# A change to a kernel

A Trainium2 kernel in Tile. Each change is traced through the code before it is run; then its result is given, and at the end why.

## The inputs

From the reference program:

~~~python
D_MODEL = 1024
BATCH = 1
SEQ = 512
DEPTH = 2
D_MIX = D_MODEL
N_MIXERS = 4
G_WIDTH = D_MIX // N_MIXERS
HEAD_DIM = 64
N_GROUP_HEADS = G_WIDTH // HEAD_DIM
D_FF = 2816
RMS_EPS = 1e-6
POOL_WINDOWS = (2, 4, 8, 16)
POOL_CH = G_WIDTH // len(POOL_WINDOWS)
RWKV_HEADS = N_GROUP_HEADS
RWKV_N = HEAD_DIM
RWKV_W_RANK = 64
RWKV_A_RANK = 32
RWKV_G_RANK = 64
RWKV_SIZES = (G_WIDTH, G_WIDTH, G_WIDTH, RWKV_W_RANK, RWKV_A_RANK, RWKV_G_RANK)
RWKV_COLS = sum(RWKV_SIZES)
RWKV_LN_EPS = 64e-5
NSA_HEADS = N_GROUP_HEADS
NSA_CMP_LEN = 32
NSA_CMP_STRIDE = 16
NSA_CMP_HIDDEN = 128
NSA_SEL_BLOCK = 64
NSA_TOP_N = 16
NSA_WINDOW = 512
NSA_QBLK = 64
NSA_FORCE_BONUS = 1e4
NSA_NEG = -1e9
NSA_SIZES = (G_WIDTH,) + (HEAD_DIM,) * 6 + (3 * NSA_HEADS,)
NSA_COLS = sum(NSA_SIZES)
CONV_WIDTH = 3
CONV_COLS = 3 * G_WIDTH
P_SIZES = (G_WIDTH, RWKV_COLS, NSA_COLS, CONV_COLS)
P_TOTAL = sum(P_SIZES)
kernel_name = "hybrid_parallel_heads_block"
~~~

The reference program's inputs, by name, type and shape:

~~~text
x: float32 [1, 512, 1024]
ffn1_norm: float32 [2, 1024]
ffn1_w_gate: float32 [2, 1024, 2816]
ffn1_w_up: float32 [2, 1024, 2816]
ffn1_w_down: float32 [2, 2816, 1024]
mix_norm: float32 [2, 1024]
w_in: float32 [2, 1024, 2604]
pool_w: float32 [2, 4, 64, 64]
pool_scale: float32 [2, 256]
rwkv_mu: float32 [2, 928]
rwkv_w0: float32 [2, 256]
rwkv_w_up: float32 [2, 64, 256]
rwkv_a0: float32 [2, 256]
rwkv_a_up: float32 [2, 32, 256]
rwkv_g_up: float32 [2, 64, 256]
rwkv_k_k: float32 [2, 256]
rwkv_k_a: float32 [2, 256]
rwkv_r_k: float32 [2, 4, 64]
rwkv_ln_w: float32 [2, 256]
rwkv_ln_b: float32 [2, 256]
nsa_q_norm: float32 [2, 64]
nsa_k_norm: float32 [2, 3, 64]
nsa_cmp_pos: float32 [2, 32, 64]
nsa_cmp_k_w1: float32 [2, 2048, 128]
nsa_cmp_k_w2: float32 [2, 128, 64]
nsa_cmp_v_w1: float32 [2, 2048, 128]
nsa_cmp_v_w2: float32 [2, 128, 64]
conv_w: float32 [2, 3, 256]
w_out: float32 [2, 1024, 1024]
ffn2_norm: float32 [2, 1024]
ffn2_w_gate: float32 [2, 1024, 2816]
ffn2_w_up: float32 [2, 1024, 2816]
ffn2_w_down: float32 [2, 2816, 1024]
~~~

## The kernel

This version passes the check below. Parts that the changes do not touch are left out, as marked.

~~~python
import math
from contextlib import ExitStack
import numpy as np
import concourse.bass as bass
import concourse.tile as tile
from concourse import mybir
from concourse._compat import with_exitstack
F32 = mybir.dt.float32
F32R = mybir.dt.float32r
I32 = mybir.dt.int32
AF = mybir.ActivationFunctionType
ALU = mybir.AluOpType
AX = mybir.AxisListType
PSUM = bass.MemoryType.PSUM
P = 128
DEPTH = 2
D = 1024
S = 512
FF = 2816
NF = FF // P
NFH = NF // 2
NCH = D // P
HD = 64
C = 64
NC = S // C
NEG = -1e9
RMS_EPS = 1e-6
LN_EPS = 64e-5
DECAY = math.exp(-0.5)
GELU_A = 0.044715
GELU_B = math.sqrt(2.0 / math.pi)
SHIFTED = ["L0", "L1", "k0", "r0", "v0", "k1", "r1", "v1"]
NAMES = "L0 L1 k0 r0 v0 KV k1 r1 v1 KS q0 q1 VS a0 a1 c0 u0 b0 c1 u1 b1".split()
NT = len(NAMES)
def _layout(entries):
    off, pos = {}, 0
    for name, width in entries:
        off[name] = (pos, width)
        pos += width
    return off, pos
CST, NCST = _layout([
# ... lines 42 to 44 left out
VEC, NVEC = _layout([
# ... lines 46 to 48 left out
MAT, NMAT = _layout([("wg", 256), ("aup", 256), ("pw", 256), ("w2k", 128), ("w2v", 64)])
def _constants():
    c = np.zeros((P, NCST), np.float32)
    def put(name, a):
        o, w = CST[name]
        c[:, o:o + w] = np.asarray(a, np.float32).reshape(P, w)
# ... lines 55 to 81 left out
    put("sl", np.broadcast_to(np.tile(slopes, 4)[None], (P, 16)))
    return c
class Net:
    PRI = (0, 0, 300, 2000, 3000)
    def __init__(self, ctx, tc):
        self.ctx, self.tc, self.nc = ctx, tc, tc.nc
        pool = lambda name, bufs, **kw: ctx.enter_context(tc.tile_pool(name=name, bufs=bufs, **kw))
        self.cst = pool("cst", 1)
        self.vp = pool("vp", 2)
        self.hp = pool("hp", 1)
# ... lines 92 to 95 left out
        self.ps = pool("ps", 1, space=PSUM)
        self.dr = pool("dr", 1, space=bass.MemoryType.DRAM)
        self.n = 0
    def nm(self, s):
        self.n += 1
        return f"{s}_{self.n}"
    def psum(self, tag, bufs):
        return self.ps.tile([P, 512], F32, tag=tag, name=self.nm(tag), bufs=bufs)
    def pd(self):
        return self.psum("d", 2)
    def pr(self):
        return self.psum("r", 2)
    def pn(self):
        return self.psum("n", 2)
    def tmp(self):
        return self.tp.tile([P, 520], F32, tag="t", name=self.nm("t"))
    def small(self, n, tag, dt=F32, bufs=2):
        return self.sm.tile([P, n], dt, tag=tag, name=self.nm(tag), bufs=bufs)
    def constants(self, cst):
        t = self.cst.tile([P, NCST], F32, tag="cst", name="cst")
        self.nc.sync.dma_start(t, cst)
        self.c = {k: t[:, o:o + w] for k, (o, w) in CST.items()}
        self.ident = self.c["ident"]
    def zeros(self):
        zero = self.tmp()
        self.nc.gpsimd.memset(zero, 0.0)
        self.adram = self.dr.tile([P, 1040], F32, tag="a", name="adram")
        self.tdram = self.dr.tile([2, P, 1040], F32, tag="t", name="tdram")
        for k in range(2):
            for q in range(2):
                self.nc.sync.dma_start(self.tdram[k, 64 * q:64 * q + 64].rearrange("b (s w) -> (b s) w", w=520), zero)
    def vectors(self, vec):
        nc = self.nc
        v = self.vp.tile([P, NVEC], F32, tag="vec", name=self.nm("vec"))
        nc.sync.dma_start(v, vec)
        self.v = {k: v[:, o:o + w] for k, (o, w) in VEC.items()}
    def derive(self, mat):
        nc = self.nc
        m = self.vp.tile([P, NMAT], F32, tag="mat", name=self.nm("mat"), bufs=1)
        nc.sync.dma_start(m, mat)
        d = self.vp.tile([P, 24], F32, tag="der", name=self.nm("der"))
        self.m = {k: m[:, o:o + w] for k, (o, w) in MAT.items()}
        self.om = d[:, 0:8]
        nc.vector.tensor_scalar(self.om, self.v["mu"], -1.0, 1.0, ALU.mult, ALU.add)
# ... lines 140 to 158 left out
        for _ in range(3):
# ... lines 160 to 162 left out
    def wload(self, src, n):
        w = self.wst.tile([P, 2048], F32, tag="w", name=self.nm("w"))
        self.nc.sync.dma_start(w[:, :n], src)
        return w
    def split(self, w, n):
        hi = self.wsp.tile([P, 1024], F32R, tag="wh", name=self.nm("wh"))
        lo = self.wsp.tile([P, 1024], F32R, tag="wl", name=self.nm("wl"))
        self.cut(hi[:, :n], lo[:, :n], w)
        return hi, lo
    def cut(self, hi, lo, w):
        self.nc.scalar.copy(hi, w)
        self.nc.vector.tensor_sub(lo, w, hi.bitcast(F32))
    def mm3(self, ps, wh, wl, xh, xl, n, first=True, last=True, order=None):
        for i, k in enumerate(order or range(n)):
            sl = slice(k * P, (k + 1) * P)
            self.nc.tensor.matmul(ps, wh[:, sl], xh[:, k], start=(first and i == 0), stop=False)
            self.nc.tensor.matmul(ps, wh[:, sl], xl[:, k], start=False, stop=False)
            self.nc.tensor.matmul(ps, wl[:, sl], xh[:, k], start=False, stop=(last and i == n - 1))
    def feed(self, c, g, h, square=True):
        nc = self.nc
        x = self.x[:, c]
        nc.scalar.activation(h[0][:, c], x, AF.Copy, scale=g[:, c:c + 1])
        nc.vector.scalar_tensor_tensor(h[1][:, c], x, g[:, c:c + 1], h[0][:, c].bitcast(F32), ALU.mult, ALU.subtract)
        if square:
            self.square(c)
    def square(self, c):
        nc = self.nc
        x = self.x[:, c]
        if c == 0:
            nc.scalar.activation(self.sq, x, AF.Square)
            return
        t = self.tmp()[:, :S]
        nc.scalar.activation(t, x, AF.Square)
        (nc.vector if c % 2 else nc.gpsimd).tensor_add(self.sq, self.sq, t)
    def htiles(self, pool):
        return [pool.tile([P, NCH, S], F32R, tag=t, name=self.nm(t)) for t in ("hh", "hl")]
    def stats(self):
        nc = self.nc
        st = self.psum("c", 1)
        for i in range(4):
            nc.tensor.matmul(st[:, i:i + 1], self.sq[:, i * P:(i + 1) * P], self.c["ones"], start=True, stop=True)
        v = self.small(4, "nv")
        nc.vector.tensor_scalar(v, st[:, 0:4], 1.0 / D, RMS_EPS, ALU.mult, ALU.add)
        y = self.small(4, "ny")
        self.rsqrt(v, y, [P, 4])
        self.inv = y
    def spread(self):
        nc = self.nc
        y = self.inv
        bc = self.psum("o", 1)
        for i in range(4):
            nc.tensor.transpose(bc[:, i * P:(i + 1) * P], y[:, i:i + 1].to_broadcast([P, P]), self.ident)
        self.rs = self.vp.tile([P, S], F32, tag="rs", name=self.nm("rs"), bufs=1)
        nc.scalar.copy(self.rs, bc)
    def gateup(self, wgu, ff):
        if self.pre:
            ws, self.pre = self.pre, None
            return ws
        w = self.wload(wgu[:, ff], 2048)
        return [self.split(w[:, o:o + 1024], 1024) for o in (0, 1024)]
    def act(self, ah, al, pg, pu):
        nc = self.nc
        t = self.tmp()[:, :S]
        nc.vector.tensor_mul(t, pg, self.rs)
        th = self.tmp()[:, :S]
        nc.scalar.activation(th, t, AF.Tanh, scale=0.5)
        nc.vector.scalar_tensor_tensor(th, th, 1.0, t, ALU.add, ALU.mult)
        nc.vector.tensor_mul(th, th, pu)
        nc.scalar.copy(ah, th)
        nc.gpsimd.tensor_sub(al, th, ah.bitcast(F32))
    def ffn(self, h, wgu, wd, g, spill):
        nc = self.nc
        nh = None
        with self.tc.tile_pool(name=self.nm("ap"), bufs=1) as ap:
            for half in range(2):
                ah = ap.tile([P, NFH, S], F32R, tag="ah", name=self.nm("ah"))
                al = ap.tile([P, NFH, S], F32R, tag="al", name=self.nm("al"))
# ... lines 240 to 279 left out
    def mix(self, h, win, wout, cmpk, cmpv, g):
# ... lines 281 to 283 left out
        def tilep(i):
# ... lines 285 to 297 left out
            else:
# ... lines 299 to 302 left out
                self.mp = self.mes.enter_context(self.tc.tile_pool(name=self.nm("mp"), bufs=1))
# ... lines 304 to 309 left out
        hp = self.hes.enter_context(self.tc.tile_pool(name=self.nm("h2"), bufs=1))
# ... lines 311 to 323 left out
    def open_x(self):
        self.xes = ExitStack()
        xp = self.xes.enter_context(self.tc.tile_pool(name=self.nm("xp"), bufs=1))
        self.sq = xp.tile([P, S], F32, tag="sq", name=self.nm("sq"))
        xp.tile([P, 72], F32, tag="gap", name=self.nm("gap"))
        self.x = xp.tile([P, NCH, S], F32, tag="x", name=self.nm("x"))
    def mt(self, name, shape, dt=F32, bufs=None):
        kw = {} if bufs is None else {"bufs": bufs}
        return self.mp.tile(shape, dt, tag=name, name=self.nm(name), **kw)
    def homes(self):
        self.L0 = self.mt("L0", [P, S])
        self.uring()
        for n in ("cblk0", "cblk1", "q0", "q1"):
            self.mt(n, [P, S])
        self.mt("T32", [P, 256], bufs=2)
    def yt(self, c):
        t = self.mt({0: "cblk0", 1: "cblk1", 6: "q0", 7: "q1"}[c], [P, S])
        self.y[c] = t
        return t
    def mixers(self, tilep, cmpk, cmpv):
# ... lines 344 to 348 left out
        PR = self.PRI
        raw = {}
        st = {}
        def at(off, fn, *a):
            save = self.tc.cur_priority
            self.tc.cur_priority = p0 + off
            r = fn(*a)
            self.tc.cur_priority = save
            return r
        def take(i, ps):
            n = NAMES[i]
            if n in SHIFTED:
                sh[n] = self.shift(ps, i)
            else:
                t = self.ring() if n in ("VS", "KV") else self.mt(n, [P, S])
                nc.vector.tensor_mul(t, ps, self.rs)
                raw[n] = t
            if "L0" in sh and "L1" in sh and "rw" not in st:
                st["rw"] = Rwkv(self, sh)
            for j in range(2):
                if all(n in sh for n in ("L0", "L1", f"k{j}", f"r{j}", f"v{j}")) and j not in st:
                    st[j] = 1
                    st["rw"].prep(j)
            if n == "KV":
                st["cmp"] = self.compress(self.cmp_blocks(raw[n]), cmpk, cmpv)
            if all(n in raw for n in ("KV", "q0", "q1", "KS", "VS")) and "L1" in sh and "u" not in st:
                st["u"] = at(PR[1], self.nsa, raw, sh["L1"], st["cmp"]) if PR[1] else self.nsa(raw, sh["L1"], st["cmp"])
        first = [tilep(i) for i in range(2)]
        for i in range(2):
            take(i, first[i])
        for i in range(2, 13):
            take(i, tilep(i))
        rw = st["rw"]
        units = st["u"]
        at(PR[0], rw.solve)
        late = self.conv(1, tilep, 18)
        def filler():
            for j in range(2):
                self.pool(j, tilep(13 + j))
            for piece in self.conv(0, tilep, 15):
                piece()
        at(PR[4], filler)
        def chain(g):
            for _ in rw.chain(g):
                pass
            rw.out(g)
        for k, _ in enumerate(units):
            if k in (1, 3, 5):
                at(PR[4] + 10 * k, late[k // 2])
            if k == 5:
                self.yh = self.hp.tile([P, NCH, S], F32R, tag="hh", name=self.nm("yh"))
                self.yl = self.hp.tile([P, NCH, S], F32R, tag="hl", name=self.nm("yl"))
        at(PR[2], chain, 0)
        at(PR[2] + 200, chain, 1)
        for c in (0, 1, 6, 7, 4, 5):
            at(PR[4] + 100, self.put, c, slice(0, S), self.y[c])
        self.tc.cur_priority = p0 + 10000
    def put(self, c, sl, src):
        self.nc.scalar.copy(self.yh[:, c, sl], src)
        self.nc.vector.tensor_sub(self.yl[:, c, sl], src, self.yh[:, c, sl].bitcast(F32))
    def ring(self):
        return self.mt("s", [P, S], bufs=7)
    def rring(self):
        return self.mt("s", [P, S], F32R, bufs=7)
    def uring(self):
        return self.mt("u", [P, 16 + S], bufs=3)
    def shift(self, ps, i):
        nc = self.nc
        name = NAMES[i]
        mi = SHIFTED.index(name)
        p = self.tmp()[:, :S]
        nc.vector.tensor_mul(p, ps, self.rs)
        m = self.tmp()
        nc.gpsimd.memset(m[:, 0:1], 0.0)
        nc.scalar.activation(m[:, 1:S + 1], p, AF.Copy, scale=self.v["mu"][:, mi:mi + 1])
        if name[0] == "L":
            t = self.L0 if name == "L0" else self.mt(name, [P, S])
        else:
            if name[0] == "v":
                vt = self.mt(name, [P, C + S])
                t = vt[:, C:]
                if name == "v0":
                    self.v0 = vt
                    nc.gpsimd.memset(vt[:, 0:C], 0.0)
            else:
                t = self.mt("kr", [P, S], bufs=4)
        nc.vector.scalar_tensor_tensor(t, p, self.om[:, mi:mi + 1], m[:, 0:S], ALU.mult, ALU.add)
        return t
    def headnorm(self, sqs, eps, psum, tmp):
        nc = self.nc
        rows = 2 * len(sqs)
        pst = psum()
        for k, sq in enumerate(sqs):
            for i in range(4):
                o = rows * i + 2 * k
                nc.tensor.matmul(pst[:, o:o + 2], sq[:, i * P:(i + 1) * P], self.c["bd"][:, 0:P:HD],
                                 start=True, stop=True)
        v = self.small(4 * rows, f"hv{rows}")
        y = self.small(4 * rows, f"hy{rows}")
        if eps is None:
            nc.vector.tensor_scalar(v, pst[:, 0:4 * rows], 1e-24, None, ALU.max)
        else:
            nc.vector.tensor_scalar(v, pst[:, 0:4 * rows], 1.0 / HD, eps, ALU.mult, ALU.add)
        self.rsqrt(v, y, [P, 4 * rows])
        y3 = y.rearrange("p (i r) -> p i r", r=rows)
        for k in range(len(sqs)):
            w = tmp()[:, :S]
            nc.scalar.copy(w.rearrange("p (i a b) -> p i a b", i=4, b=HD),
                           y3[:, :, 2 * k:2 * k + 2].unsqueeze(3).to_broadcast([P, 4, 2, HD]))
            b = psum()
            for i in range(4):
                nc.tensor.transpose(b[:, i * P:(i + 1) * P], w[:, i * P:(i + 1) * P], self.ident)
            yield b
    def nsa(self, raw, L1, cmp):
        nc = self.nc
        v, c = self.v, self.c
        Q = [raw["q0"], raw["q1"]]
        KS, VS = raw["KS"], raw["VS"]
        VT = self.mt("VT", [P, 2, 4, P], F32R)
        pv = self.pn()
        for i in range(4):
            nc.tensor.transpose(pv[:, i * P:(i + 1) * P], VS[:, i * P:(i + 1) * P], self.ident)
        for br in range(2):
            src = pv.rearrange("p (i d) -> p i d", i=4)[:, :, 64 * br:64 * br + 64]
# ... lines 473 to 483 left out
        for br, hs in enumerate(halves):
# ... lines 485 to 495 left out
        pg = self.pn()
# ... lines 497 to 506 left out
        def at(fn, *a):
            nonlocal p1
            save, self.tc.cur_priority = self.tc.cur_priority, p1
            r = fn(*a)
            p1, self.tc.cur_priority = self.tc.cur_priority, save
            return r
# ... lines 513 to 568 left out
        def run():
            yt = self.mt("T16", [P, 2, S])
            self.y[4], self.y[5] = yt[:, 0], yt[:, 1]
            prev = None
            for u in units:
                sc = at(scores, *u)
                if prev is not None:
                    at(values, *prev)
                prev = (sc, *u)
                yield
            at(values, *prev)
# ... lines 580 to 630 left out
        pk = self.pn()
# ... lines 632 to 657 left out
    def compressed(self, Q, kbd, vc, gh):
# ... lines 659 to 666 left out
        E = self.mt("KS", [P, S]).rearrange("p (i h n) -> p i h n", i=4, h=4)
        ef = E.rearrange("p i h n -> p (i h n)")
        e3 = E.rearrange("p i h n -> p (i h) n")
        bc = lambda a: a.unsqueeze(2).to_broadcast([P, 16, 32])
# ... lines 671 to 685 left out
    def conv(self, j, tilep, i):
# ... lines 687 to 689 left out
        def gate():
            pc = tilep(i)
            st["c"] = self.uring()[:, :S]
            nc.vector.tensor_mul(st["c"], pc, self.rs)
            nc.gpsimd.tensor_mul(st["c"], st["c"], self.rs)
        def taps():
            pu = tilep(i + 1)
            z = self.uring()[:, :S + 2]
            nc.gpsimd.memset(z[:, 0:2], 0.0)
            nc.vector.tensor_mul(z[:, 2:], st["c"], pu)
            t = self.yt(6 + j)
            nc.scalar.activation(t, z[:, 0:S], AF.Copy, scale=cw[:, j:j + 1])
            for w in (1, 2):
                nc.vector.scalar_tensor_tensor(t, z[:, w:w + S], cw[:, 2 * w + j:2 * w + j + 1], t, ALU.mult, ALU.add)
            nc.gpsimd.tensor_mul(t, t, self.rs)
        def close():
            pb = tilep(i + 2)
            nc.vector.tensor_mul(self.y[6 + j], self.y[6 + j], pb)
        return [gate, taps, close]
    def pool(self, j, pa):
        nc = self.nc
        u = self.uring()
        nc.gpsimd.memset(u[:, 0:16], 0.0)
        nc.vector.tensor_mul(u[:, 16:], pa, self.rs)
        a = self.uring()
        b = self.uring()
        add = nc.gpsimd.tensor_add
        add(a[:, 1:], u[:, 1:], u[:, :-1])
        nc.gpsimd.memset(a[:, 0:1], 0.0)
        if j == 1:
            nc.gpsimd.memset(b[:, 0:2], 0.0)
            add(b[:, 2:], a[:, 2:], a[:, :-2])
            nc.gpsimd.memset(a[:, 0:4], 0.0)
            add(a[:, 4:], b[:, 4:], b[:, :-4])
        sh = 2 if j == 0 else 8
        nc.gpsimd.tensor_copy(b[0:64, 16:], a[0:64, 16:])
        add(b[64:, 16:], a[64:, 16:], a[64:, 16 - sh:S + 16 - sh])
        tot = b[:, 16:]
        fix = self.c["pfix"][:, j * 16:(j + 1) * 16]
        nc.vector.tensor_mul(a[:, 0:16], tot[:, 0:16], fix)
        nc.vector.scalar_tensor_tensor(tot, tot, self.c["pinv"][:, j:j + 1], u[:, 16:], ALU.mult, ALU.subtract)
        nc.vector.tensor_sub(tot[:, 0:16], a[:, 0:16], u[:, 16:32])
        pp = self.pn()
        nc.tensor.matmul(pp, self.m["pw"][:, j * P:(j + 1) * P], tot, start=True, stop=True)
        nc.scalar.activation(self.yt(j), pp, AF.Copy, scale=self.v["ps"][:, j:j + 1])
class Rwkv:
    def __init__(self, net, sh):
        self.net, self.sh = net, sh
        nc = net.nc
        self.T0 = sh["L0"]
        nc.scalar.activation(self.T0, self.T0, AF.Tanh, scale=net.c["sc"])
        nc.vector.tensor_scalar(self.T0[64:], self.T0[64:], 0.5, 0.5, ALU.mult, ALU.add)
        self.sav = net.mt("sav", [P, NC, 2, 2, HD])
        self.KR, self.AK, self.W, self.bv = [], [], [], []
        self.Hb = []
        for i in range(5):
            h = net.mt(f"H{i}", [P, 2, P])
            nc.gpsimd.memset(h, 0.0)
            self.Hb.append(h)
    def prep(self, j):
        net = self.net
        nc, v, c, sh, sav = net.nc, net.v, net.c, self.sh, self.sav
        js = slice(j * P, (j + 1) * P)
        k, r, vv = sh[f"k{j}"], sh[f"r{j}"], sh[f"v{j}"]
        psw = net.pr()
        nc.tensor.matmul(psw, net.m["wg"][0:64, js], self.T0[0:64], start=True, stop=True)
        lw = net.tmp()[:, :S]
        nc.scalar.activation(lw, psw, AF.Tanh, bias=net.hw0[:, j:j + 1], scale=0.5)
        nc.vector.tensor_scalar(lw, lw, -0.5 * DECAY, -0.5 * DECAY, ALU.mult, ALU.add)
        psa = net.pr()
        nc.tensor.matmul(psa, net.m["aup"][0:32, js], sh["L1"][0:32], start=True, stop=True)
        tha = net.tmp()[:, :S]
        nc.scalar.activation(tha, psa, AF.Tanh, bias=net.ha0[:, j:j + 1], scale=0.5)
        cs = net.tmp()[:, :S]
        nc.vector.tensor_tensor_scan(cs, c["rmask"], lw, 0.0, ALU.mult, ALU.add)
        E = net.tmp()[:, :NC * (C + 1)].rearrange("p (a b) -> p a b", b=C + 1)
        nc.gpsimd.memset(E[:, :, 0:1], 1.0)
        nc.scalar.activation(E[:, :, 1:], cs.rearrange("p (a b) -> p a b", b=C), AF.Exp)
        Em = net.tmp()[:, :S].rearrange("p (a b) -> p a b", b=C)
        nc.scalar.activation(Em, cs.rearrange("p (a b) -> p a b", b=C), AF.Exp, scale=-1.0)
        w = net.mt(f"W{j}", [P, NC])
        nc.gpsimd.tensor_copy(w, E[:, :, C])
        self.W.append(w)
        sq = net.tmp()[:, :S]
        nc.scalar.activation(sq, k, AF.Square, scale=v["kk"][:, j:j + 1])
        rb = next(net.headnorm([sq], None, net.pr, net.tmp))
        kk = net.tmp()[:, :S]
        nc.vector.scalar_tensor_tensor(kk, k, v["kk"][:, j:j + 1], rb, ALU.mult, ALU.mult)
        kr = net.mt(f"KR{j}", [P, NC, 2, C])
        r3 = lambda a: a.rearrange("p (a b) -> p a b", b=C)
        nc.vector.tensor_mul(kr[:, :, 0], r3(kk), E[:, :, 0:C])
        nc.vector.tensor_mul(kr[:, :, 1], r3(r), E[:, :, 1:])
        ak = net.mt(f"AK{j}", [P, NC, 2, C])
        nc.vector.scalar_tensor_tensor(kk, tha, 1.0, kk, ALU.add, ALU.mult)
        nc.vector.scalar_tensor_tensor(ak[:, :, j], r3(kk), -0.5, Em, ALU.mult, ALU.mult)
        nc.vector.tensor_scalar(tha, tha, net.hka[:, j:j + 1], net.oka[:, j:j + 1], ALU.mult, ALU.add)
        nc.vector.tensor_mul(tha, tha, k)
        nc.vector.tensor_mul(ak[:, :, 1 - j], r3(tha), Em)
        nc.vector.scalar_tensor_tensor(tha, tha, v["rk"][:, j:j + 1], r, ALU.mult, ALU.mult)
        for g in range(2):
            pv = net.pr()
            for cc in range(4):
                ch = 4 * g + cc
                if j == 0:
                    nc.tensor.transpose(pv[:, cc * P:(cc + 1) * P], net.v0[:, ch * C:(ch + 2) * C], net.ident)
                else:
                    nc.tensor.transpose(pv[0:64, cc * P:(cc + 1) * P], vv[:, ch * C:(ch + 1) * C], net.ident)
            hs = slice(64 * (1 - j), 64 * (2 - j))
            nc.scalar.copy(sav[hs, 4 * g:4 * g + 4, j].rearrange("p a b d -> p a (b d)"),
                           pv[hs].rearrange("p (a b) -> p a b", b=P))
        pb = net.pr()
        nc.tensor.matmul(pb, c["bd"], tha, start=True, stop=True)
        nc.vector.tensor_mul(vv, vv, pb)
        self.bv.append(vv)
        self.KR.append(kr)
        self.AK.append(ak)
    def chain(self, g):
        net = self.net
        nc, sav, KR, W = net.nc, self.sav, self.KR, self.W
        M, T64 = self.M, self.T64
        for cc in range(4):
            ch = 4 * g + cc
            H = self.Hb[ch % 5]
            pr = net.psum("c", 1)
            for j in range(2):
                a, b = slice(64 * j, 64 * j + 64), slice(64 * (1 - j), 64 * (2 - j))
                if ch > 0:
                    nc.tensor.matmul(pr[a, 0:P], KR[j][:, ch, 0], H[:, j], start=True, stop=False)
                for hp in range(2):
                    o = pr[a, hp * 64:hp * 64 + 64]
                    nc.tensor.matmul(o, M[b, j, hp, ch, 0], sav[b, ch, j, hp], start=(ch == 0),
                                     stop=(ch == 0 or hp == 1))
            R = net.mt("R", [P, P], bufs=2)
            nc.scalar.copy(R, pr[:, :P])
            pa = net.psum("c", 1)
            for j in range(2):
                a = slice(64 * j, 64 * j + 64)
                for hp in range(2):
                    hs = slice(64 * hp, 64 * hp + 64)
                    nc.tensor.matmul(pa[a, hs], T64[a, hp, ch], R[a, hs], start=True, stop=True)
            nc.scalar.copy(sav[0:64, ch, 0].rearrange("p b d -> p (b d)"), pa[0:64, :P])
            nc.vector.tensor_copy(sav[64:, ch, 1].rearrange("p b d -> p (b d)"), pa[64:, :P])
            if ch == NC - 1:
                yield
                return
            phs = net.psum("c", 1)
            for j in range(2):
                for hp in range(2):
                    hs = slice(64 * hp, 64 * hp + 64)
                    nc.tensor.matmul(phs[hs, j * 64:j * 64 + 64],
                                     self.AK[j][:, ch].rearrange("p a b -> p (a b)")[:, hs], sav[:, ch, j, hp],
                                     start=True, stop=True)
            Hn = self.Hb[(ch + 1) % 5]
            for hp in range(2):
                hs = slice(64 * hp, 64 * hp + 64)
                p3 = phs[hs, 0:P].rearrange("p (j v) -> p j v", v=HD)
                if ch == 0:
                    nc.vector.tensor_copy(Hn[hs, :, hs], p3)
                else:
                    for j in range(2):
                        nc.vector.scalar_tensor_tensor(Hn[hs, j, hs], H[hs, j, hs], W[j][hs, ch:ch + 1],
                                                       p3[:, j], ALU.mult, ALU.add)
            yield
    def out(self, g):
        net = self.net
        nc, v, sav, KR = net.nc, net.v, self.sav, self.KR
        M = self.M
        py = []
        for j in range(2):
            p = net.pr()[:, 0:256]
            p4 = p.rearrange("p (c h v) -> p c h v", c=2, h=2)
            for cc in range(4):
                ch = 4 * g + cc
                H = self.Hb[ch % 5]
                par = slice(64 * (ch % 2), 64 * (ch % 2) + 64)
                if ch > 0:
                    nc.tensor.matmul(p4[par, cc // 2].rearrange("p h v -> p (h v)"), KR[j][:, ch, 1], H[:, j],
                                     start=True, stop=False)
                for hp in range(2):
                    nc.tensor.matmul(p4[par, cc // 2, hp], M[:, j, hp, ch, 1], sav[:, ch, j, hp], start=(ch == 0),
                                     stop=(ch == 0 or hp == 1))
            py.append(p)
        y = self.ln(py)
        pt = net.pr()
        for j in range(2):
            for cc in range(2):
                i = 2 * j + cc
                nc.tensor.transpose(pt[:, i * P:(i + 1) * P], y[:, j, cc].rearrange("p h v -> p (h v)"), net.ident)
        ts_ = slice(256 * g, 256 * g + 256)
        t = net.tmp()[:, :S]
        for j in range(2):
            tj = t[:, 256 * j:256 * j + 256]
            nc.scalar.activation(tj, pt[:, 256 * j:256 * j + 256], AF.Identity, bias=v["lnb"][:, j:j + 1],
                                 scale=v["lnw"][:, j:j + 1])
            nc.vector.tensor_add(tj, tj, self.bv[j][:, ts_])
        pg = net.pr()
        for j in range(2):
            nc.tensor.matmul(pg[:, 256 * j:256 * j + 256], net.m["wg"][64:, j * P:(j + 1) * P], self.T0[64:, ts_],
                             start=True, stop=True)
        nc.vector.tensor_mul(t, t, pg)
        for j in range(2):
            net.put(2 + j, ts_, t[:, 256 * j:256 * j + 256])
    def ln(self, py):
        net = self.net
        nc = net.nc
        bc = lambda a: a.unsqueeze(2).to_broadcast([P, 4, HD])
        y = net.tmp()[:, :S].rearrange("p (j c h v) -> p j c h v", j=2, c=2, h=2)
        yf = y.rearrange("p j c h v -> p j (c h) v")
        mu = net.small(8, "lmu")
        for j in range(2):
            nc.vector.tensor_reduce(mu[:, 4 * j:4 * j + 4], py[j].rearrange("p (a v) -> p a v", v=HD), AX.X, ALU.add)
        nc.vector.tensor_scalar(mu, mu, 1.0 / HD, None, ALU.mult)
        for j in range(2):
            nc.vector.tensor_sub(yf[:, j], py[j].rearrange("p (a v) -> p a v", v=HD), bc(mu[:, 4 * j:4 * j + 4]))
        t = net.tmp()[:, :S]
        nc.scalar.activation(t, y.rearrange("p j c h v -> p (j c h v)"), AF.Square)
        var = net.small(8, "lvar")
        nc.vector.tensor_reduce(var, t.rearrange("p (a v) -> p a v", v=HD), AX.X, ALU.add)
        nc.vector.tensor_scalar(var, var, 1.0 / HD, LN_EPS, ALU.mult, ALU.add)
        rs = net.small(8, "lrs")
        net.rsqrt(var, rs, [P, 8])
        ya = y.rearrange("p j c h v -> p (j c h) v")
        nc.vector.tensor_mul(ya, ya, rs.unsqueeze(2).to_broadcast([P, 8, HD]))
        return y
    def solve(self):
        net = self.net
        nc, c, KR, AK, W = net.nc, net.c, self.KR, self.AK, self.W
        dma = nc.sync.dma_start
        M = net.mt("M", [P, 2, 2, NC, 2, C])
        for j in range(2):
            for hp in range(2):
                hs = slice(64 * hp, 64 * hp + 64)
                for g in range(2):
                    pm = net.pr()
                    for i in range(4):
                        ch = 4 * g + i
                        nc.tensor.matmul(pm[:, i * P:(i + 1) * P], AK[j][hs, ch].rearrange("p a b -> p (a b)"),
                                         KR[j][hs, ch].rearrange("p a b -> p (a b)"), start=True, stop=True)
                    nc.vector.tensor_mul(M[:, j, hp, 4 * g:4 * g + 4].rearrange("p c a b -> p c (a b)"),
                                         pm.rearrange("p (i a) -> p i a", i=4),
                                         c["msk"].unsqueeze(1).to_broadcast([P, 4, P]))
        ad, td = net.adram, net.tdram
        av = ad.rearrange("(j b s) w -> j b (s w)", j=2, s=4)[:, :, 0:C * C].rearrange("j b (s t) -> j s b t", t=C)
        for j in range(2):
            dma(av[j], M[64 * j:64 * j + 64, j, :, :, 0].rearrange("s h c t -> s (h c) t"))
        blk = net.mt("T32", [P, 256], bufs=2).rearrange("p (a b) -> p a b", b=16)
        dma(blk, ad[:, 0:1024].rearrange("b (i t) -> b i t", t=C)[:, :, 0:16])
        Tb = net.tmp()[:, :S].rearrange("p (k a b) -> p k a b", k=2, a=16)
        tmp = net.tmp()
        eng = nc.vector
        nc.gpsimd.memset(Tb, 0.0)
        nc.gpsimd.memset(Tb[:, 0].rearrange("p a b -> p (a b)")[:, 0:256:17], 1.0)
        T = Tb[:, 0]
        for s in range(15):
            n = 15 - s
            m = tmp[:, :n * (s + 1)].rearrange("p (a b) -> p a b", b=s + 1)
            eng.tensor_mul(m, blk[:, s, s + 1:16].unsqueeze(2).to_broadcast([P, n, s + 1]),
                           T[:, s, 0:s + 1].unsqueeze(1).to_broadcast([P, n, s + 1]))
            eng.tensor_add(T[:, s + 1:, 0:s + 1], T[:, s + 1:, 0:s + 1], m)
        eng.tensor_copy(Tb[:, 1], T.rearrange("p a b -> p b a"))
        T16 = net.mt("T16", [P, 2, NC, C])
        TT = net.mt("TT", [P, 2, NC, C])
        for k in range(2):
# ... lines 953 to 955 left out
        for k in range(2):
            for j in range(2):
                dma((T16, TT)[k][64 * j:64 * j + 64].rearrange("s h c t -> s (h c) t"), tv[k, j])
        f = lambda t: t.rearrange("p c t -> p (c t)")
        pair = lambda t, n: t.rearrange("p (c t) -> p c t", t=n)
        insts = [(j, cc) for cc in range(NC) for j in range(2)]
        top = lambda j: slice(64 * j, 64 * j + 32)
        bot = lambda j: slice(64 * j + 32, 64 * j + 64)
        NO, U, pt, p2, T32 = {}, {}, {}, {}, {}
        for hp in range(2):
            NO[hp] = pair(net.tmp()[:, :S], C)
            for j in range(2):
                a = slice(64 * j, 64 * j + 64)
                nc.gpsimd.tensor_mul(NO[hp][a], M[a, j, hp, :, 0], c["off1"][a].unsqueeze(1).to_broadcast([64, NC, C]))
            pu = net.pr()
            for j, cc in insts:
                a = slice(64 * j, 64 * j + 64)
                nc.tensor.matmul(pu[a, cc * C:cc * C + C], NO[hp][a, cc], T16[a, hp, cc], start=True, stop=True)
            U[hp] = pair(net.tmp()[:, :S], C)
            nc.scalar.copy(f(U[hp]), pu)
        for hp in range(2):
            p2 = net.pr()
            for j, cc in insts:
                o = cc * 32
                nc.tensor.matmul(p2[top(j), o:o + 32], TT[top(j), hp, cc, 0:32], U[hp][top(j), cc, 0:32], start=True, stop=True)
            T32[hp] = net.mt("T32", [P, 256], bufs=2).rearrange("p (c t) -> p c t", t=32)
            for j in range(2):
                nc.vector.tensor_add(T32[hp][top(j)], pair(p2[top(j), 0:256], 32), T16[top(j), hp, :, 0:32])
            pt = net.pr()
            for j, cc in insts:
                a = slice(64 * j, 64 * j + 64)
                nc.tensor.matmul(pt[a, cc * C:cc * C + C], U[hp][a, cc], TT[a, hp, cc], start=True, stop=True)
            nc.vector.tensor_add(f(TT[:, hp]), f(TT[:, hp]), pt)
        for hp in range(2):
            p3 = net.pr()
            for j, cc in insts:
                o = cc * 32
                nc.tensor.matmul(p3[bot(j), o:o + 32], M[top(j), j, hp, cc, 0, 32:64], T32[hp][top(j), cc],
                                 start=True, stop=True)
            for j in range(2):
                nc.scalar.copy(f(T32[hp][bot(j)]), p3[bot(j), 0:256])
        for hp in range(2):
            p4 = net.pr()
            for j, cc in insts:
                o = cc * 32
                nc.tensor.matmul(p4[top(j), o:o + 32], T32[hp][bot(j), cc], TT[bot(j), hp, cc, 32:64],
                                 start=True, stop=True)
            for j in range(2):
                nc.vector.tensor_copy(TT[top(j), hp, :, 32:64], pair(p4[top(j), 0:256], 32))
        for g in range(2):
            for j in range(2):
                ake = net.tmp()[:, :S].rearrange("p (a b) -> p a b", b=P)
                akv = AK[j][:, 4 * g:4 * g + 4].rearrange("p c a b -> p c (a b)")
                nc.vector.tensor_mul(ake, akv, W[j][:, 4 * g:4 * g + 4].unsqueeze(2).to_broadcast([P, 4, P]))
                pk = net.pr()
                for cc in range(4):
                    nc.tensor.transpose(pk[:, cc * P:(cc + 1) * P], ake[:, cc], net.ident)
                nc.scalar.copy(akv, pk.rearrange("p (c a) -> p c a", c=4))
        self.M, self.T64 = M, TT
@with_exitstack
def tile_hybrid_trunk(ctx, tc, x, cst, vec, mat, win, wout, g1, d1, g2, d2, cmpk, cmpv, out):
    nc = tc.nc
    net = Net(ctx, tc)
    net.open_x()
    net.xd = net.dr.tile([P, NCH, S], F32, tag="xd", name="xd")
    net.out = out
    net.vectors(vec[0])
    w = net.wst.tile([P, 2048], F32, tag="w", name="w_first")
    nc.sync.dma_start(w[:, :1024], g1[0][:, 0, :1024])
    for c in range(NCH):
        nc.sync.dma_start(net.x[:, c], x[c * P:(c + 1) * P])
    nc.sync.dma_start(w[:, 1024:], g1[0][:, 0, 1024:])
    net.constants(cst)
    h = net.htiles(net.hp)
    net.pre = [net.split(w[:, :1024], 1024)]
    for c in range(NCH):
        net.feed(c, net.v["g1"], h, False)
    net.pre.append(net.split(w[:, 1024:], 1024))
    for c in range(NCH):
        net.square(c)
    def late():
        net.derive(mat[0])
        net.zeros()
    net.late = late
    for l in range(DEPTH):
        h = net.ffn(h, g1[l], d1[l], net.v["gm"], True)
        h = net.mix(h, win[l], wout[l], cmpk[l], cmpv[l], net.v["g2"])
        if l + 1 < DEPTH:
            net.vectors(vec[l + 1])
            net.derive(mat[l + 1])
            h = net.ffn(h, g2[l], d2[l], net.v["g1"], False)
            net.hes.close()
        else:
            net.ffn(h, g2[l], d2[l], None, False)
    net.hes.close()
    net.xes.close()
def _arrange(i):
    L = DEPTH
    f = lambda n: np.asarray(i[n])
    def chan(a):
        return a.reshape(L, -1, P).transpose(0, 2, 1)
    W = f("w_in")
    A, B = 0, 256
    N = B + 928
    V = N + 652
# ... lines 1061 to 1071 left out
    for n in NAMES:
        for e in cols[n]:
            parts.append(W[:, :, e[0]:e[0] + e[1]] if isinstance(e, tuple) else e)
    win = np.concatenate(parts, 2).reshape(L, NCH, P, NT, P).transpose(0, 2, 3, 1, 4).reshape(L, P, NT, D)
    wout = f("w_out").reshape(L, NCH, P, NCH, P).transpose(0, 2, 3, 1, 4).reshape(L, P, NCH, D)
    def gu(n):
        a = np.stack([f(f"{n}_w_gate"), f(f"{n}_w_up")], 1)
        return a.reshape(L, 2, NCH, P, NF, P).transpose(0, 3, 4, 1, 2, 5).reshape(L, P, NF, 2 * D)
    def dn(n):
        a = f(f"{n}_w_down").reshape(L, 2, NFH, P, NCH, P)
        return a.transpose(0, 3, 1, 4, 2, 5).reshape(L, P, 2, NCH, NFH * P)
    mu = f("rwkv_mu")
# ... lines 1084 to 1087 left out
    vecs = [chan(f("ffn1_norm")), chan(f("mix_norm")), chan(f("ffn2_norm")), chan(mus), chan(f("rwkv_w0")),
            chan(f("rwkv_a0")), chan(f("rwkv_k_k")), chan(f("rwkv_k_a")), chan(f("rwkv_r_k").reshape(L, 256)),
            chan(f("rwkv_ln_w")), chan(f("rwkv_ln_b")), chan(np.tile(f("nsa_q_norm"), (1, 2))),
            chan(np.concatenate([kn[:, 1], kn[:, 2]], 1)), chan(np.tile(kn[:, 0], (1, 2))),
# ... lines 1092 to 1094 left out
    def put(name, a, r0=0, c0=0):
        o = MAT[name][0] + c0
        mat[:, r0:r0 + a.shape[1], o:o + a.shape[2]] = a
# ... lines 1098 to 1103 left out
    put("w2k", np.tile(f("nsa_cmp_k_w2"), (1, 1, 2)))
# ... lines 1105 to 1111 left out
def kernel(**inputs):
# ... lines 1113 to 1116 left out
    for name, a in _arrange(inputs).items():
        a = np.ascontiguousarray(a)
        arrays[f"in_{name}"] = a
        args.append(nc.dram_tensor(f"in_{name}", a.shape, mybir.dt.from_np(a.dtype), kind="ExternalInput").ap())
    out = nc.dram_tensor("out", (D, S), F32, kind="ExternalOutput").ap()
# ... lines 1122 to 1126 left out
~~~

## The check

Each version is built for the chip and then run in the instruction-level simulator with its race detector on. The run must end, and the outputs must be finite and agree with the reference within bounds. A version can fail by a data race, a semaphore race, a deadlock, NaN or inf, wrong values, a read of memory that it has not written, or a refusal by the build. The simulator fills memory that was never written with NaN and refuses most reads of bytes that still belong to an earlier tile. Tile gives a tile its slot at its first write; tiles of one tag take their slots in the order in which the code first writes them, while other ready work may be reordered; a deadlock over slots is found when the kernel is built.

## Change 1, to the kernel above

~~~diff
--- before.py
+++ after.py
@@ -389,8 +389,7 @@
                 piece()
         at(PR[4], filler)
         def chain(g):
-            for _ in rw.chain(g):
-                pass
+            rw.chain(g)
             rw.out(g)
         for k, _ in enumerate(units):
             if k in (1, 3, 5):
@@ -407,9 +406,9 @@
         self.nc.scalar.copy(self.yh[:, c, sl], src)
         self.nc.vector.tensor_sub(self.yl[:, c, sl], src, self.yh[:, c, sl].bitcast(F32))
     def ring(self):
-        return self.mt("s", [P, S], bufs=7)
+        return self.mt("s", [P, S], bufs=6)
     def rring(self):
-        return self.mt("s", [P, S], F32R, bufs=7)
+        return self.mt("s", [P, S], F32R, bufs=6)
     def uring(self):
         return self.mt("u", [P, 16 + S], bufs=3)
     def shift(self, ps, i):
@@ -741,11 +740,7 @@
         nc.vector.tensor_scalar(self.T0[64:], self.T0[64:], 0.5, 0.5, ALU.mult, ALU.add)
         self.sav = net.mt("sav", [P, NC, 2, 2, HD])
         self.KR, self.AK, self.W, self.bv = [], [], [], []
-        self.Hb = []
-        for i in range(5):
-            h = net.mt(f"H{i}", [P, 2, P])
-            nc.gpsimd.memset(h, 0.0)
-            self.Hb.append(h)
+        self.H = net.mt("H", [P, NC, 2, HD])
     def prep(self, j):
         net = self.net
         nc, v, c, sh, sav = net.nc, net.v, net.c, self.sh, self.sav
@@ -803,71 +798,103 @@
         self.bv.append(vv)
         self.KR.append(kr)
         self.AK.append(ak)
+    def early(self, M):
+        net = self.net
+        nc, sav, KR, AK, W = net.nc, self.sav, self.KR, self.AK, self.W
+        self.KT = net.mt("KT", [P, NC, 2, HD])
+        for g in range(2):
+            pk, pm = net.pr(), net.pr()
+            for j in range(2):
+                a, b = slice(64 * j, 64 * j + 64), slice(64 * (1 - j), 64 * (2 - j))
+                for cc in range(4):
+                    ch = 4 * g + cc
+                    nc.tensor.matmul(pk[a, cc * P:(cc + 1) * P], KR[j][:, ch, 0], net.ident, start=True, stop=True)
+                    for hp in range(2):
+                        o = cc * P + hp * HD
+                        nc.tensor.matmul(pm[a, o:o + HD], M[b, j, hp, ch, 0], sav[b, ch, j, hp], start=True, stop=True)
+            nc.scalar.copy(self.KT[:, 4 * g:4 * g + 4].rearrange("p c h k -> p (c h k)"), pk)
+            self.take(g, pm)
+        for g in range(2):
+            for j in range(2):
+                ake = net.tmp()[:, :S].rearrange("p (a b) -> p a b", b=P)
+                akv = AK[j][:, 4 * g:4 * g + 4].rearrange("p c a b -> p c (a b)")
+                nc.vector.tensor_mul(ake, akv, W[j][:, 4 * g:4 * g + 4].unsqueeze(2).to_broadcast([P, 4, P]))
+                pk = net.pr()
+                for cc in range(4):
+                    nc.tensor.transpose(pk[:, cc * P:(cc + 1) * P], ake[:, cc], net.ident)
+                nc.scalar.copy(akv, pk.rearrange("p (c a) -> p c a", c=4))
+    def take(self, g, ps):
+        nc, sav = self.net.nc, self.sav
+        for j, copy in enumerate((nc.scalar.copy, nc.vector.tensor_copy)):
+            a = slice(64 * j, 64 * j + 64)
+            copy(sav[a, 4 * g:4 * g + 4, j].rearrange("p c h v -> p c (h v)"), ps[a].rearrange("p (c x) -> p c x", c=4))
+    def carry(self):
+        net = self.net
+        nc, sav, KR, AK, M, T64 = net.nc, self.sav, self.KR, self.AK, self.M, self.T64
+        each = lambda g: [(j, cc, hp, 4 * g + cc, slice(64 * j, 64 * j + 64)) for cc in range(4) for j in range(2)
+                          for hp in range(2)]
+        for g in range(2):
+            pg, pu = net.pr(), net.pr()
+            for j, cc, hp, ch, a in each(g):
+                o = cc * P + hp * HD
+                nc.tensor.matmul(pg[a, o:o + HD], T64[a, hp, ch], self.KT[a, ch, hp], start=True, stop=True)
+            for j, cc, hp, ch, a in each(g):
+                o = cc * P + hp * HD
+                nc.tensor.matmul(pu[a, o:o + HD], T64[a, hp, ch], sav[a, ch, j, hp], start=True, stop=True)
+            for j, copy in enumerate((nc.scalar.copy, nc.vector.tensor_copy)):
+                a = slice(64 * j, 64 * j + 64)
+                copy(M[a, j, :, 4 * g:4 * g + 4, 0], pg[a].rearrange("p (c h k) -> p h c k", c=4, h=2))
+            self.take(g, pu)
+        for g in range(2):
+            pp = [net.pr(), net.pr()]
+            for j, cc, hp, ch, a in each(g):
+                hs, o = slice(64 * hp, 64 * hp + 64), cc * HD
+                nc.tensor.matmul(pp[j][hs, o:o + HD], M[a, j, hp, ch, 0],
+                                 AK[j][a, ch].rearrange("p a b -> p (a b)")[:, hs], start=True, stop=True)
+            for j, cc, hp, ch, a in each(g):
+                hs, o = slice(64 * hp, 64 * hp + 64), 256 + cc * HD
+                nc.tensor.matmul(pp[j][hs, o:o + HD], M[a, j, hp, ch, 0], M[a, j, hp, ch, 1], start=True, stop=True)
+            for j in range(2):
+                part = lambda o: pp[j][:, o:o + 256].rearrange("p (c k) -> p c k", c=4)
+                cs = slice(4 * g, 4 * g + 4)
+                nc.scalar.copy(KR[j][:, cs, 0], part(0))
+                nc.vector.tensor_add(KR[j][:, cs, 1], KR[j][:, cs, 1], part(256))
     def chain(self, g):
         net = self.net
-        nc, sav, KR, W = net.nc, self.sav, self.KR, self.W
-        M, T64 = self.M, self.T64
-        for cc in range(4):
-            ch = 4 * g + cc
-            H = self.Hb[ch % 5]
-            pr = net.psum("c", 1)
-            for j in range(2):
-                a, b = slice(64 * j, 64 * j + 64), slice(64 * (1 - j), 64 * (2 - j))
-                if ch > 0:
-                    nc.tensor.matmul(pr[a, 0:P], KR[j][:, ch, 0], H[:, j], start=True, stop=False)
-                for hp in range(2):
-                    o = pr[a, hp * 64:hp * 64 + 64]
-                    nc.tensor.matmul(o, M[b, j, hp, ch, 0], sav[b, ch, j, hp], start=(ch == 0),
-                                     stop=(ch == 0 or hp == 1))
-            R = net.mt("R", [P, P], bufs=2)
-            nc.scalar.copy(R, pr[:, :P])
-            pa = net.psum("c", 1)
-            for j in range(2):
-                a = slice(64 * j, 64 * j + 64)
+        nc, sav, KR, AK, W, H = net.nc, self.sav, self.KR, self.AK, self.W, self.H
+        for ch in range(4 * g, min(4 * g + 4, NC - 1)):
+            p = net.psum("c", 1)
+            for j in range(2):
+                o = slice(j * HD, j * HD + HD)
                 for hp in range(2):
                     hs = slice(64 * hp, 64 * hp + 64)
-                    nc.tensor.matmul(pa[a, hs], T64[a, hp, ch], R[a, hs], start=True, stop=True)
-            nc.scalar.copy(sav[0:64, ch, 0].rearrange("p b d -> p (b d)"), pa[0:64, :P])
-            nc.vector.tensor_copy(sav[64:, ch, 1].rearrange("p b d -> p (b d)"), pa[64:, :P])
-            if ch == NC - 1:
-                yield
-                return
-            phs = net.psum("c", 1)
-            for j in range(2):
-                for hp in range(2):
-                    hs = slice(64 * hp, 64 * hp + 64)
-                    nc.tensor.matmul(phs[hs, j * 64:j * 64 + 64],
-                                     self.AK[j][:, ch].rearrange("p a b -> p (a b)")[:, hs], sav[:, ch, j, hp],
-                                     start=True, stop=True)
-            Hn = self.Hb[(ch + 1) % 5]
-            for hp in range(2):
-                hs = slice(64 * hp, 64 * hp + 64)
-                p3 = phs[hs, 0:P].rearrange("p (j v) -> p j v", v=HD)
-                if ch == 0:
-                    nc.vector.tensor_copy(Hn[hs, :, hs], p3)
-                else:
-                    for j in range(2):
-                        nc.vector.scalar_tensor_tensor(Hn[hs, j, hs], H[hs, j, hs], W[j][hs, ch:ch + 1],
-                                                       p3[:, j], ALU.mult, ALU.add)
-            yield
+                    nc.tensor.matmul(p[hs, o], AK[j][:, ch].rearrange("p a b -> p (a b)")[:, hs], sav[:, ch, j, hp],
+                                     start=True, stop=(ch == 0))
+                if ch > 0:
+                    for hp in range(2):
+                        hs = slice(64 * hp, 64 * hp + 64)
+                        nc.tensor.matmul(p[hs, o], KR[j][hs, ch, 0], H[hs, ch, j], start=False, stop=True)
+            if ch == 0:
+                nc.vector.tensor_copy(H[:, 1].rearrange("p j v -> p (j v)"), p[:, 0:P])
+            else:
+                for j in range(2):
+                    nc.vector.scalar_tensor_tensor(H[:, ch + 1, j], H[:, ch, j], W[j][:, ch:ch + 1],
+                                                   p[:, j * HD:j * HD + HD], ALU.mult, ALU.add)
     def out(self, g):
         net = self.net
         nc, v, sav, KR = net.nc, net.v, self.sav, self.KR
         M = self.M
         py = []
-        for j in range(2):
-            p = net.pr()[:, 0:256]
-            p4 = p.rearrange("p (c h v) -> p c h v", c=2, h=2)
-            for cc in range(4):
-                ch = 4 * g + cc
-                H = self.Hb[ch % 5]
-                par = slice(64 * (ch % 2), 64 * (ch % 2) + 64)
-                if ch > 0:
-                    nc.tensor.matmul(p4[par, cc // 2].rearrange("p h v -> p (h v)"), KR[j][:, ch, 1], H[:, j],
-                                     start=True, stop=False)
-                for hp in range(2):
-                    nc.tensor.matmul(p4[par, cc // 2, hp], M[:, j, hp, ch, 1], sav[:, ch, j, hp], start=(ch == 0),
-                                     stop=(ch == 0 or hp == 1))
+        for hp in range(2):
+            hs = slice(64 * hp, 64 * hp + 64)
+            p = net.pr()[:, 0:256].rearrange("p (j c v) -> p j c v", j=2, c=2)
+            for j in range(2):
+                for cc in range(4):
+                    ch = 4 * g + cc
+                    o = p[64 * (ch % 2):64 * (ch % 2) + 64, j, cc // 2]
+                    nc.tensor.matmul(o, M[:, j, hp, ch, 1], sav[:, ch, j, hp], start=True, stop=(ch == 0))
+                    if ch > 0:
+                        nc.tensor.matmul(o, KR[j][hs, ch, 1], self.H[hs, ch, j], start=False, stop=True)
             py.append(p)
         y = self.ln(py)
         pt = net.pr()
@@ -892,15 +919,14 @@
     def ln(self, py):
         net = self.net
         nc = net.nc
-        bc = lambda a: a.unsqueeze(2).to_broadcast([P, 4, HD])
         y = net.tmp()[:, :S].rearrange("p (j c h v) -> p j c h v", j=2, c=2, h=2)
-        yf = y.rearrange("p j c h v -> p j (c h) v")
         mu = net.small(8, "lmu")
-        for j in range(2):
-            nc.vector.tensor_reduce(mu[:, 4 * j:4 * j + 4], py[j].rearrange("p (a v) -> p a v", v=HD), AX.X, ALU.add)
+        m4 = mu.rearrange("p (j c h) -> p j c h", j=2, c=2)
+        for hp in range(2):
+            nc.vector.tensor_reduce(m4[:, :, :, hp], py[hp], AX.X, ALU.add)
         nc.vector.tensor_scalar(mu, mu, 1.0 / HD, None, ALU.mult)
-        for j in range(2):
-            nc.vector.tensor_sub(yf[:, j], py[j].rearrange("p (a v) -> p a v", v=HD), bc(mu[:, 4 * j:4 * j + 4]))
+        for hp in range(2):
+            nc.vector.tensor_sub(y[:, :, :, hp], py[hp], m4[:, :, :, hp].unsqueeze(3).to_broadcast([P, 2, 2, HD]))
         t = net.tmp()[:, :S]
         nc.scalar.activation(t, y.rearrange("p j c h v -> p (j c h v)"), AF.Square)
         var = net.small(8, "lvar")
@@ -934,6 +960,7 @@
             dma(av[j], M[64 * j:64 * j + 64, j, :, :, 0].rearrange("s h c t -> s (h c) t"))
         blk = net.mt("T32", [P, 256], bufs=2).rearrange("p (a b) -> p a b", b=16)
         dma(blk, ad[:, 0:1024].rearrange("b (i t) -> b i t", t=C)[:, :, 0:16])
+        self.early(M)
         Tb = net.tmp()[:, :S].rearrange("p (k a b) -> p k a b", k=2, a=16)
         tmp = net.tmp()
         eng = nc.vector
@@ -1002,16 +1029,8 @@
                                  start=True, stop=True)
             for j in range(2):
                 nc.vector.tensor_copy(TT[top(j), hp, :, 32:64], pair(p4[top(j), 0:256], 32))
-        for g in range(2):
-            for j in range(2):
-                ake = net.tmp()[:, :S].rearrange("p (a b) -> p a b", b=P)
-                akv = AK[j][:, 4 * g:4 * g + 4].rearrange("p c a b -> p c (a b)")
-                nc.vector.tensor_mul(ake, akv, W[j][:, 4 * g:4 * g + 4].unsqueeze(2).to_broadcast([P, 4, P]))
-                pk = net.pr()
-                for cc in range(4):
-                    nc.tensor.transpose(pk[:, cc * P:(cc + 1) * P], ake[:, cc], net.ident)
-                nc.scalar.copy(akv, pk.rearrange("p (c a) -> p c a", c=4))
         self.M, self.T64 = M, TT
+        self.carry()
 @with_exitstack
 def tile_hybrid_trunk(ctx, tc, x, cst, vec, mat, win, wout, g1, d1, g2, d2, cmpk, cmpv, out):
     nc = tc.nc
~~~

### Trace

1. The hunks, in order.
- `mixers.chain`: `rw.chain(g)` becomes a plain call.
- `ring`, `rring`: tag "s" goes from 7 to 6 slots.
- `Rwkv.__init__`: five zeroed `H{i}` tiles become one tile `H` [P, 8, 2, 64], with no memset.
- New `early`, `take`, `carry`: tile `KT`, PSUM tag "r" (2 slots), rewrites of `sav`, `M`, `KR`, `AK`.
- `chain`: one "c" bank per chunk, writing `H[:, ch + 1]`.
- `out`, `ln`: `py` is indexed by hp.
- `solve`: `early(M)` is called after the `blk` DMA, the `ake` block moves into it, `carry()` runs last.

2. Row tiles. The Trainium skill, "PSUM — Partial Sum Buffer", states that different row tiles may not write one bank at once. It reports the collision for one bank and quadrant, from row tiles of one tiling mode. "TensorE: Matmul & The Clock Gate" in the Trainium skill states that the operands' start partition sets the row tile, and that matmuls in distinct row groups overlap. Program order on TensorE therefore does not separate such writes. Each new bank is checked for two row tiles on the same partitions.

3. `early`, bank `pm`. The operands are `M[b, ...]` and `sav[b, ...]`, and the output is `pm[a, o:o + HD]`. For j=0, rows 64..127 write partitions 0..63. For j=1, rows 0..63 write partitions 64..127. Each quadrant has one row tile. Offsets run 0, 64, ... 448 at cc=3, hp=1, ending at 512. `pk` uses all 128 rows only, with output [64, 128] = `KR[j][:, ch, 0]` transposed, last columns 384..511.

4. `carry`, banks `pg`, `pu`, `pp`. `pg[a]` and `pu[a]` take operands on `a`: rows 0..63 go to partitions 0..63, rows 64..127 to 64..127. `pp[j][hs]` takes operands on `a`, fixed by j, so bank `pp[0]` sees rows 0..63 only and `pp[1]` rows 64..127 only. The line `pp = [net.pr(), net.pr()]` closes this case. Columns end at 256 + 192 + 64 = 512.

5. `chain` and `out`. In `chain`, `p[hs, o]` gets a 128-row matmul, then `KR[j][hs, ch, 0]` with rows equal to the output partitions. Partitions 0..63 see only the half tile at row 0, and 64..127 only the one at row 64. In `out`, the bank belongs to one hp, so its 64-row matmuls all start at row 64·hp. What remains is a 128-row matmul followed by a 64-row one into the same element. These share array rows, and the measured overlap concerns distinct row groups. The Trainium skill does not say more about a change of tile size, so some risk stays here.

6. Written-bits. `chain` at ch=1, j=0: `start=True` on `p[0:64, 0:64]` clears quadrants 0-1, and the hp=1 matmul clears quadrants 2-3 only. The two `start=False` matmuls find their bits set and add. For j=1 the starts clear the bits over the finished columns 0..63, whose data stay. In `out`, `start=True` on `o` is followed at once by `start=False` on the same `o`. ch=0 has a single matmul.

7. Is `H` read unwritten? `chain(0)` runs ch 0..3. ch=0 reads no H and writes `H[:, 1]` from `p[:, 0:P]`, all 128 partitions written. ch=3 writes `H[:, 4]`. `chain(1)` runs ch 4..6 (`min(8, 7)`) and writes `H[:, 5..7]`. `out(0)` reads H 1..3 and `out(1)` reads H 4..7, guarded by `if ch > 0`. `H[:, 0]` is never read. The removed memsets zeroed off-diagonal blocks that the new layout lacks.

8. Is `sav[a, ..., j]` written before use? `prep` writes half `b` of `sav[:, :, j]`. `take(g, pm)` fills half `a` with Mv, `pu` reads it, and `take(g, pu)` overwrites it with T·Mv. `KT` is fully written by two copies of `pk`. In `ln`, `py[hp]` covers both parities, j 0..1 and c 0..1, and `m4[..., hp]` fills all 8 columns.

9. Algebra. Write A·B for `matmul(lhsT=A, rhs=B)` = AᵀB. The old code had R[t,v] = Σk kk[k,t]H[k,v] + Mv, and sa = T64·R.
- G = T64·KT gives G[s,k], with sa = U + Σk G[s,k]H[k,v], where U = T64·Mv.
- The old update was Hn = W·H + AKᵀ·sav over all 128 rows. The sa rows are half `a`, matching `ak[:, :, j]` after the transpose. The extra term is Σk' (Σs G[s,k']AK[s,k])H[k',v]. `pp` part 0 is [k' on `hs`, k], which is the lhsT that `chain` takes from `KR[j][hs, ch, 0]`.
- The old output was r·H + M1·sav. The extra term Σs G[s,k]M1[s,t] is part 256, added into `KR[j][:, cs, 1]`.
- `W[j][:, ch:ch + 1]` is per key channel on the same partitions as `H`.
- `y` keeps its (j c h v) layout, which the transposes in `out` expect.

10. Overwrites. `carry` overwrites `M[a, j, :, ..., 0]` with G. Its earlier readers are the `av` DMA, `NO` and `p3`, all traced before, and Tile orders the write after them. Shapes agree: [64, hp 2, c 4, 64] against `"p (c h k) -> p h c k"`. `AK` is overwritten after the M matmuls read it. `KR[..., 0]` is overwritten after `early` reads it. `carry` writes only half `a`, index 0, so `M[b, ..., 0]` and index 1 stay intact.

11. Engines on PSUM. `take` reads one bank from ScalarE (0..63) and VectorE (64..127), different quadrants. `part(0)` on ScalarE and `part(256)` on VectorE share quadrants of one tile, and Tile serializes two engines on one bank within a tile. Every new VectorE op has at most one PSUM tensor input, and SBUF inputs start at partition 0. No GpSimd op touches PSUM.

12. Slots of "r". `pk, pm` take both slots. Their releases need only the `KT` copy and `take`, which wait on no later "r" tile. `pg, pu` and `pp` behave alike. In `out`, both `py` tiles are held through `ln`, which takes no "r" tile in its printed lines, and `pt` follows their release. `ake` is consumed before `Tb` is needed.

13. Space in `mp`, bytes per partition. Removed: H tiles 5×1024, R 2×512, one "s" slot 2048, total 8192. Added: `H` 4096 and `KT` 4096, total 8192. The net is zero.

14. Does "s" survive with 6 slots? The printed users are `VS` and `KV`. The others lie in nsa, scores, values, cmp_blocks and compress, which are left out, so the live count cannot be formed.

15. Weighing. No printed line gives a certain fault. The possible ones, in order of meeting, are a build-time slot deadlock on "s" (step 14), then a bank conflict between the 128-row and 64-row matmuls (step 5). The riskiest new access is the pair of row tiles in `carry`, closed by `pp = [net.pr(), net.pr()]`. The forecast is a pass, with the deadlock as the main alternative.

Verdict before the run: it passes the check (chance of passing: 66 in 100).

### Result

The version passed the check. It also gave the right result on a Trainium2 chip.

## Why change 1 passed

A near version failed with a data race:

~~~text
PsumBankConflict: PSUM bank conflict (core 0): PE WRITE(r_881_4997) and the earlier PE WRITE(r_881_4997) both use PSUM bank 3, partitions 64-95, and nothing orders them: the earlier instruction is PE instruction #2535 and engine PE is only synchronized with PE instructions through #2531. PSUM collision: two Tensor Engine matmuls from different row tiles (stationary operands at SBUF partitions 0 and 64, tiling mode 64x64) write the same PSUM bank quadrant (partitions 64-127 and 64-127) without ordering. The PE array runs different row tiles of one tiling mode concurrently; on trn2 this is NRT error 1004 (PSUM_COLLISION) at 4 or more fp32 columns per matmul and silently wrong sums at 1-2 colum [cut]
~~~

From that version to this one:

~~~diff
--- before.py
+++ after.py
@@ -886,12 +886,11 @@
         M = self.M
         py = []
-        for j in range(2):
-            p = net.pr()[:, 0:256]
-            p4 = p.rearrange("p (c h v) -> p c h v", c=2, h=2)
-            for cc in range(4):
-                ch = 4 * g + cc
-                par = slice(64 * (ch % 2), 64 * (ch % 2) + 64)
-                for hp in range(2):
-                    hs, o = slice(64 * hp, 64 * hp + 64), p4[par, cc // 2, hp]
+        for hp in range(2):
+            hs = slice(64 * hp, 64 * hp + 64)
+            p = net.pr()[:, 0:256].rearrange("p (j c v) -> p j c v", j=2, c=2)
+            for j in range(2):
+                for cc in range(4):
+                    ch = 4 * g + cc
+                    o = p[64 * (ch % 2):64 * (ch % 2) + 64, j, cc // 2]
                     nc.tensor.matmul(o, M[:, j, hp, ch, 1], sav[:, ch, j, hp], start=True, stop=(ch == 0))
                     if ch > 0:
@@ -921,13 +920,12 @@
         net = self.net
         nc = net.nc
-        bc = lambda a: a.unsqueeze(2).to_broadcast([P, 4, HD])
         y = net.tmp()[:, :S].rearrange("p (j c h v) -> p j c h v", j=2, c=2, h=2)
-        yf = y.rearrange("p j c h v -> p j (c h) v")
         mu = net.small(8, "lmu")
-        for j in range(2):
-            nc.vector.tensor_reduce(mu[:, 4 * j:4 * j + 4], py[j].rearrange("p (a v) -> p a v", v=HD), AX.X, ALU.add)
+        m4 = mu.rearrange("p (j c h) -> p j c h", j=2, c=2)
+        for hp in range(2):
+            nc.vector.tensor_reduce(m4[:, :, :, hp], py[hp], AX.X, ALU.add)
         nc.vector.tensor_scalar(mu, mu, 1.0 / HD, None, ALU.mult)
-        for j in range(2):
-            nc.vector.tensor_sub(yf[:, j], py[j].rearrange("p (a v) -> p a v", v=HD), bc(mu[:, 4 * j:4 * j + 4]))
+        for hp in range(2):
+            nc.vector.tensor_sub(y[:, :, :, hp], py[hp], m4[:, :, :, hp].unsqueeze(3).to_broadcast([P, 2, 2, HD]))
         t = net.tmp()[:, :S]
         nc.scalar.activation(t, y.rearrange("p j c h v -> p (j c h v)"), AF.Square)
~~~

The weakest place is `out`. The matmul `nc.tensor.matmul(o, KR[j][hs, ch, 1], self.H[hs, ch, j], start=False, stop=True)` uses 64 rows starting at partition 64·hp, while its output partitions follow `ch % 2`, not hp.

The deciding rule is in the Trainium skill, "PSUM — Partial Sum Buffer": two row tiles of one tiling mode must not write one bank and quadrant unordered. The message agrees.

The near version took one bank per j with `for hp in range(2)` innermost. At ch=1 both hp matmuls write partitions 64..127 of that bank, from rows 0 and 64. This is likely the pair in the message: "partitions 0 and 64, tiling mode 64x64", outputs "64-127 and 64-127". ch=0 is skipped by `if ch > 0`, so ch=1 is the first case. The 128-row matmul issued between the two was not counted as ordering.

This version makes `for hp in range(2)` the outer loop, with `p = net.pr()[:, 0:256]` inside it. Each bank then sees one 64-row tile, and the two live tiles sit in different banks.

The kernel before the change also used one bank per j, but its matmul took all 128 rows, `KR[j][:, ch, 1]` against a zero-padded `H[:, j]`.

The trace in hindsight. Step 5 decided it: "the bank belongs to one hp, so its 64-row matmuls all start at row 64·hp", using the rule of step 2. Step 15 named `carry` as the riskiest access, whereas the near version broke in `out`. The space sum of step 13 recounts to 8192 bytes removed and 8192 added.

Step 14 rested on left-out lines, and step 12 on the unprinted `rsqrt` and the slot count of tag "t". The successful build settles both: six "s" slots give no deadlock. The doubt in step 5 about a 128-row matmul followed by a 64-row one raised no conflict in the check, and the chip run gave the right result.

To carry over. When a change replaces a 128-row matmul over a zero-padded operand by 64-row matmuls, list for each PSUM tile the operand start partitions that write each quadrant. Where rows 0 and 64 in one tiling mode reach the same output partitions of one bank unordered, give each row tile its own PSUM tile.
